# A change to a kernel

A Trainium2 kernel in raw Bass. Each change is traced through the code before it is run; then its result is given, and at the end why.

## The inputs

From the reference program:

~~~python
D_MODEL = 2048
BATCH = 1
SEQ = 256
DEPTH = 1
DEC_BATCH = 8
DEC_SEQ = 4
PAST_LEN = 2048
PAGE_SIZE = 128
N_META = 16
D_ATTN = D_MODEL // 2
N_HEADS = 8
HEAD_DIM = D_ATTN // (2 * N_HEADS)
D_CONV = D_MODEL - D_ATTN
CONV_W = 31
D_FF = 4 * D_MODEL
D_IN = 3 * D_ATTN + 2 * D_CONV
Q_BLOCK = 128
EPS = 1e-6
NEG_INF = -1e30
kernel_name = "hymba_diffattn_conformer_step"
_drawn_inputs = setup_inputs
def setup_inputs(seed: int = 0) -> dict:
    key = jax.random.key(seed)
    ks = jax.random.split(key, 24)
    f32 = jnp.float32
    n_pages = PAST_LEN // PAGE_SIZE
    n_used = DEC_BATCH * n_pages
    n_phys = n_used + max(1, n_used // 4)
    nrm = lambda k, s, sc: jax.random.normal(k, s, f32) * sc
    page_table = jax.random.permutation(ks[5], n_phys)[:n_used].reshape(DEC_BATCH, n_pages).astype(jnp.int32)
    return {
        "x_prompt": nrm(ks[0], (BATCH, SEQ, D_MODEL), 1.0),
        "x_sample": nrm(ks[1], (DEC_BATCH, DEC_SEQ, D_MODEL), 1.0),
        "cache_k": nrm(ks[2], (DEPTH, n_phys, PAGE_SIZE, 2 * N_HEADS, HEAD_DIM), 1.0),
        "cache_v": nrm(ks[3], (DEPTH, n_phys, PAGE_SIZE, N_HEADS, 2 * HEAD_DIM), 1.0),
        "state_conv": nrm(ks[4], (DEPTH, DEC_BATCH, CONV_W - 1, D_CONV), 0.5),
        "page_table": page_table,
        "meta_tokens": nrm(ks[6], (N_META, D_MODEL), 1.0),
        "attn_norm": 1.0 + nrm(ks[7], (DEPTH, D_MODEL), 0.02),
        "w_in": nrm(ks[8], (DEPTH, D_MODEL, D_IN), D_MODEL ** -0.5),
        "q_norm": 1.0 + nrm(ks[9], (DEPTH, HEAD_DIM), 0.02),
        "k_norm": 1.0 + nrm(ks[10], (DEPTH, HEAD_DIM), 0.02),
        "lambda_q1": nrm(ks[11], (DEPTH, HEAD_DIM), 0.1),
        "lambda_k1": nrm(ks[12], (DEPTH, HEAD_DIM), 0.1),
        "lambda_q2": nrm(ks[13], (DEPTH, HEAD_DIM), 0.1),
        "lambda_k2": nrm(ks[14], (DEPTH, HEAD_DIM), 0.1),
        "attn_subln": 1.0 + nrm(ks[15], (DEPTH, 2 * HEAD_DIM), 0.02),
        "dw_w": nrm(ks[16], (DEPTH, CONV_W, D_CONV), CONV_W ** -0.5),
        "dw_b": nrm(ks[17], (DEPTH, D_CONV), 0.02),
        "conv_ln_g": 1.0 + nrm(ks[18], (DEPTH, D_CONV), 0.02),
        "conv_ln_b": nrm(ks[19], (DEPTH, D_CONV), 0.02),
        "w_out": nrm(ks[20], (DEPTH, D_ATTN + D_CONV, D_MODEL), (D_ATTN + D_CONV) ** -0.5),
        "mlp_norm": 1.0 + nrm(ks[21], (DEPTH, D_MODEL), 0.02),
        "w_up": nrm(ks[22], (DEPTH, D_MODEL, D_FF), D_MODEL ** -0.5),
        "w_down": nrm(ks[23], (DEPTH, D_FF, D_MODEL), D_FF ** -0.5),
    }
def setup_inputs(seed=0):
    import zlib
    import numpy as np
    out = dict(_drawn_inputs(seed))
    spreads = {}
    factors = {'q_norm': 4.788,
     'lambda_k2': 3.01,
     'attn_subln': 5.583,
     'dw_b': 3.783,
     'conv_ln_g': 6.409,
     'conv_ln_b': 7.408,
     'mlp_norm': 3.364}
    for name, (base, spread) in spreads.items():
        noise = np.random.default_rng([zlib.crc32(name.encode()), seed]).standard_normal(out[name].shape)
        drawn = base * np.exp(spread * noise) if base else spread * noise
        out[name] = __import__('jax').numpy.asarray(drawn.astype(out[name].dtype))
    for name, factor in factors.items():
        out[name] = (out[name] * factor).astype(out[name].dtype)
    return out
~~~

## The kernel

This version passes the check below. Parts that the changes do not touch are left out, as marked.

~~~python
from contextlib import ExitStack
import concourse.bass as bass
import concourse.mybir as mybir
F32 = mybir.dt.float32
F32R = mybir.dt.float32r
I32 = mybir.dt.int32
ALU = mybir.AluOpType
ACT = mybir.ActivationFunctionType
AX = mybir.AxisListType.X
ds = bass.ds
P = 128
EPS = 1e-6
NEG_INF = -1e30
LAMBDA_INIT = 0.2
N_META = 16
SEQ = 256
N_SEQ = 8
DEC = 4
N_SMP = N_SEQ * DEC
T_P = N_META + SEQ
T = T_P + N_SMP
T_OUT = T - N_META
# ... lines 23 to 28 left out
TAPS = 31
D_FF = 8192
D_IN = 3 * D_ATTN + 2 * D_CONV
N_PAGES = 16
VC = 512
MT = VC // P
CK = 2
NC = KT // CK
RAW = 4
SPL = 2
KR = 4
# ... lines 40 to 44 left out
PAST = N_PAGES * P
SG = 4
NG = N_PAGES // SG
# ... lines 48 to 52 left out
HB = 4
ATT_S = PAIR_V
CONV_S = 4
# ... lines 56 to 70 left out
NAT = [(0, 128), (128, 128), (256, 16), (T_P, N_SMP)]
def build_step(nc, x_prompt, x_sample, cache_k, cache_v, state_conv, page_table, meta_tokens,
# ... lines 73 to 76 left out
    with ctx:
        def sb(name, shape, dt=F32):
            return ctx.enter_context(nc.sbuf_tensor(name, shape, dt))
# ... lines 80 to 86 left out
        def sem(name):
            return ctx.enter_context(nc.semaphore(name))
        ident = sb("ident", [P, P])
        ones = sb("ones", [P, P])
        new_mask = sb("new_mask", [N_SMP, N_SEQ, DEC])
# ... lines 92 to 99 left out
        pages_sb = sb("pages_sb", [1, N_SEQ * N_PAGES], I32)
# ... lines 101 to 109 left out
        (v_nat, k_nat, prob, probT, causal), (a_hi, a_lo) = aliased(
            [("v_nat", [P, 4, D_ATTN], F32), ("k_nat", [P, 4, D_ATTN], F32), ("prob", [P, 2, T_P], F32),
# ... lines 112 to 116 left out
        (x_nat, st_nat), (y_nat, y_smp), (page,) = aliased(
            [("x_nat", [P, 3, D], F32), ("st_nat", [120, 2, D_CONV], F32)],
            [("y_nat", [P, 2, D], F32), ("y_smp", [N_SMP, D], F32)],
# ... lines 120 to 124 left out
        pT = sb("pT", [P, N_PAGES, SC])
        s_rows = sb("s_rows", [SC, PAST + N_SMP])
# ... lines 127 to 133 left out
        s_cur = sb("s_cur", [N_SMP, SC])
        o_rows = sb("o_rows", [SC, 4 * P])
        s_new = sb("s_new", [N_SMP, N_SEQ, N_H, QC])
# ... lines 137 to 144 left out
        v_st = flat_tmp[:, 2 * SEQ:2 * SEQ + 3 * P].rearrange("p (i d) -> p i d", d=P)
        sq_st = flat_tmp[:, 7 * P:9 * P]
        acc = ctx.enter_context(nc.psum_tensor("acc", [P, MT, 512], F32))
# ... lines 148 to 167 left out
        acc_free = sem("acc_free")
# ... lines 169 to 183 left out
        exp_ok = sem("exp_ok")
        sel_v = sem("sel_v")
        pt_mm = sem("pt_mm")
        pt_a = sem("pt_a")
        pt_d = sem("pt_d")
        an_mm = sem("an_mm")
        sn_t = sem("sn_t")
        sn_a = sem("sn_a")
        an_ok = sem("an_ok")
        pv_mm = sem("pv_mm")
        or_ok = sem("or_ok")
        ex_mm = sem("ex_mm")
        o_ok = sem("o_ok")
        gate_e = sem("gate_e")
# ... lines 198 to 204 stand in the diff
        st_ok = sem("st_ok")
        zq_ok = sem("zq_ok")
        pa_s = sem("pa_s")
        pa_max = sem("pa_max")
        pa_exp = sem("pa_exp")
        pa_v = sem("pa_v")
        pa_t = sem("pa_t")
        pa_tc = sem("pa_tc")
        pa_o = sem("pa_o")
        pa_oc = sem("pa_oc")
        nw_m = sem("nw_m")
        nw_v = sem("nw_v")
        sub_sq = sem("sub_sq")
        sub_mm = sem("sub_mm")
        sub_rt = sem("sub_rt")
        sub_v = sem("sub_v")
        cv_p = sem("cv_p")
        cv_s = sem("cv_s")
# ... lines 223 to 249 left out
        def w_chunk(w, row, col):
            return w[ds(row, CK * P), ds(col, VC)].rearrange("(k p) n -> p k n", p=P)
        block = ctx.enter_context(nc.Block())
        @block.sync
        def _(sp):
# ... lines 255 to 259 left out
            def load_page(s, j, keys, wait=None):
                r = sp.value_load(pages_sb[0:1, ds(N_PAGES * s + j, 1)], min_val=0, max_val=n_phys - 1)
                src = k_pages if keys else v_pages
                slot = j % KR + (0 if keys else KR)
                if wait:
                    sp.wait_ge(*wait)
                sp.dma_start(page[:, slot], src[ds(r, 1)].rearrange("a p n -> p (a n)"))\
                  .then_inc(page_in[slot], 16)
            xp = x_prompt[0]
            sp.dma_start(x_nat[0:N_META, 0, :], meta_tokens).then_inc(x_in[0], 16)
            sp.dma_start(x_nat[N_META:P, 0, :], xp[0:P - N_META, :]).then_inc(x_in[0], 16)
            sp.dma_start(x_nat[:, 1, :], xp[P - N_META:2 * P - N_META, :]).then_inc(x_in[1], 16)
            sp.dma_start(x_nat[0:16, 2, :], xp[2 * P - N_META:SEQ, :]).then_inc(x_in[2], 16)
# ... lines 273 to 286 left out
            def body(ks, vs, n, nxt=None, first=False):
                for j in range(N_PAGES + 2):
                    if ks is not None and j < N_PAGES:
                        load_page(ks, j, True, None if first and j < KR else (kT_mm[1], N_PAGES * ks + j - KR + 1))
                    if vs is not None and j >= 2:
                        i = j - 2
                        load_page(vs, i, False, (pv_mm, KR + N_PAGES * vs + i - KR + 1))
                    if n is not None and j % 2 == 1 and j < N_PAGES:
# ... lines 295 to 337 left out
        def _(pool):
            def row(v):
                return v.rearrange("(a n) -> a n", n=P)
            pool.dma_start(vec_nat[V_ATTN:V_ATTN + 16, :], row(attn_norm[0])).then_inc(small_in, 16)
            pool.dma_start(vec_nat[V_MLP:V_MLP + 16, :], row(mlp_norm[0])).then_inc(small_in, 16)
            pool.dma_start(vec_nat[V_DWB:V_DWB + 8, :], row(dw_b[0])).then_inc(small_in, 16)
            pool.dma_start(vec_nat[V_LNG:V_LNG + 8, :], row(conv_ln_g[0])).then_inc(small_in, 16)
            pool.dma_start(vec_nat[V_LNB:V_LNB + 8, :], row(conv_ln_b[0])).then_inc(small_in, 16)
            pool.dma_start(vec_nat[V_SUB:V_SUB + 1, :], attn_subln).then_inc(small_in, 16)
            for half in range(2):
                pool.dma_start(vec_nat[V_Q:V_Q + 1, HD * half:HD * (half + 1)], q_norm).then_inc(small_in, 16)
                pool.dma_start(vec_nat[V_K:V_K + 1, HD * half:HD * (half + 1)], k_norm).then_inc(small_in, 16)
# ... lines 350 to 355 left out
            pool.affine_select(out=ident[:], in_=ident[:], compare_op=ALU.not_equal, fill=1.0, base=0,
                               pattern=[[-1, P]], channel_multiplier=1).then_inc(consts, 1)
            pool.affine_select(out=new_mask[:], in_=new_mask[:], compare_op=ALU.is_ge, fill=NEG_INF, base=0,
# ... lines 359 to 364 left out
            pool.affine_select(out=new_mask[:], in_=new_mask[:], compare_op=ALU.is_ge, fill=NEG_INF, base=0,
# ... lines 366 to 369 left out
            pool.affine_select(out=pick[:], in_=pick[:], compare_op=ALU.not_equal, fill=1.0, base=0,
                               pattern=[[-DEC, 2], [-QC, N_H], [-1, DEC]], channel_multiplier=1).then_inc(consts, 1)
            for b in range(2):
                for s in range(4):
                    pool.dma_start(st_nat[30 * s:30 * (s + 1), b, :], st[4 * b + s]).then_inc(state_in, 16)
            pool.dma_start(cw_nat[:, :], dw_w[0]).then_inc(state_in, 16)
            pool.dma_start(pages_sb[0:1, :], page_table.rearrange("s (a n) -> a (s n)", a=1)).then_inc(pages_in, 16)
            for i, v in enumerate((lambda_q1, lambda_q2, lambda_k1, lambda_k2)):
                pool.dma_start(lam_in[0:1, i, :], v).then_inc(state_in, 16)
            kp = k_prompt[0, 0].rearrange("t h d -> t (h d)")
            vp = v_prompt[0, 0].rearrange("t h d -> t (h d)")
            ks = k_sample[0].rearrange("b t h d -> (b t) (h d)")
            vs = v_sample[0].rearrange("b t h d -> (b t) (h d)")
            for s in range(N_SEQ):
# ... lines 384 to 391 stand in the diff
            pool.wait_ge(acc_ok, MT * Q_V)
            pool.memset(causal[:], 0.0).then_inc(causal_ok, 1)
            pool.wait_ge(causal_ok, 1)
            pool.affine_select(out=causal[:], in_=causal[:], compare_op=ALU.is_ge, fill=NEG_INF, base=0,
# ... lines 396 to 403 stand in the diff
                    .then_inc(kc_out, 16)
            pool.wait_ge(gate_v, 24)
            pool.wait_ge(set_v, 9)
            pool.tensor_copy(ext[:, :, :, TAPS - 1:], z[:, 24:32, PAD + T_P:ZW].rearrange("p c (s t) -> p c s t", t=DEC))\
                .then_inc(cv_s, 1)
            full = [P, 8, N_SEQ, DEC]
            bias = vec[:, V_DWB:V_DWB + 8].unsqueeze(2).unsqueeze(3).to_broadcast(full)
            pool.wait_ge(nat_mm, 8)
            pool.tensor_copy(c_smp, bias).then_inc(cv_s, 1)
            for j in range(TAPS):
                tap = taps[:, :, j:j + 1].unsqueeze(3).to_broadcast(full)
                pool.wait_ge(cv_s, 2 + 2 * j)
                pool.tensor_tensor(c_prod[:], ext[:, :, :, j:j + DEC], tap, ALU.mult).then_inc(cv_s, 1)
# ... lines 417 to 419 left out
        def _(pe):
# ... lines 421 to 424 left out
            def products(n, kt, hi, lo, c0, width, tile=None):
                slot = kt // CK % SPL
                if kt % CK == 0:
                    pe.wait_ge(lo_ok, RAW + NC * n + kt // CK + 1)
                for m in range(MT):
                    if kt == 0:
                        pe.wait_ge(acc_free, MT * n + m + 1)
                    wh = w_hi[:, slot, kt % CK, P * m:P * (m + 1)]
                    wl = w_lo[:, slot, kt % CK, P * m:P * (m + 1)]
                    t = kt if tile is None else tile
                    ah, al = hi[:, t, c0:c0 + width], lo[:, t, c0:c0 + width]
                    out = acc[:, m, 0:width]
# ... lines 437 to 441 left out
                    elif kt % CK == CK - 1 and m == MT - 1:
# ... lines 443 to 448 left out
            for kt in range(KT):
                if kt >= 4:
                    pe.wait_ge(x_kept, kt - 3)
                for t, (t0, n) in enumerate(TOK):
                    last = transpose(acc[:, kt % 4, t0:t0 + n], x_nat[0:n, t, P * kt:P * (kt + 1)],
# ... lines 454 to 456 left out
            for kt in range(KT):
# ... lines 458 to 473 left out
                if kt == 8:
                    pe.wait_ge(set_v, 14)
                    for t, (t0, n) in enumerate(TOK):
# ... lines 477 to 487 left out
            for h in range(N_H):
                for i in range(2):
                    rows = slice(HD * i, HD * (i + 1))
                    last = mm(aux[0:N_SMP, i, 0:N_SEQ * N_H * DEC].rearrange("p (s h t) -> p s h t", h=N_H, t=DEC)[:, :, h, :],
                              z[rows, 8 + h, PAD + T_P:PAD + T],
                              z[rows, h, PAD + T_P:PAD + T].rearrange("p (s t) -> p s t", t=DEC), start=True, stop=True)
# ... lines 494 to 498 left out
            def turn_keys(s, j):
                pe.wait_ge(page_in[j % KR], 16 * (NG * s + j // KR + 1))
                for half in range(2):
                    pe.wait_ge(kT_ok[half], N_PAGES * s + j + 1)
                    for h in range(4):
                        last = transpose(aux[:, half, P * h:P * (h + 1)],
                                         page[:, j % KR, P * (4 * half + h):P * (4 * half + h + 1)], ident[:])
                    last.then_inc(kT_mm[half], 1)
            def score(s, j):
                pe.wait_ge(kT_ok[0], 1 + N_PAGES * s + j + 1)
                pe.wait_ge(kT_ok[1], 1 + N_PAGES * s + j + 1)
# ... lines 510 to 517 left out
            def turn_probs(s, half):
                if half == 0:
# ... lines 520 to 522 left out
                for g in (2 * half, 2 * half + 1):
# ... lines 524 to 529 left out
            def new_keys(vs, ks):
                if vs is not None:
# ... lines 532 to 535 left out
                    mm(aux[0:N_SMP, 3, SC:SC + N_H * DEC], s_rows[:, PAST:PAST + N_SMP],
                       pick_s[:].rearrange("p a c t -> p (a c t)"), start=True, stop=True).then_inc(an_mm, 1)
                if ks is not None:
                    pe.wait_ge(qc_ok, 3 * (ks + 1))
                    pe.sem_inc(pe_go, 1)
                    transpose(aux[0:SC, 3, 0:N_SMP], s_cur[:], ident[0:N_SMP, 0:N_SMP]).then_inc(sn_t, 1)
            def values(s, j, keys):
# ... lines 543 to 547 left out
                for half in range(2):
                    rows = slice(SC // 2 * half, SC // 2 * (half + 1))
                    last = mm(aux[rows, 3, :], pT[:, j, rows], page[:, KR + j % KR, 512 * half:512 * (half + 1)],
                              start=(j == 0), stop=(j == N_PAGES - 1))
                last.then_inc(pv_mm, 1)
            def body(ks, vs, n, middle=None, end=None, finish=None):
                for j in range(N_PAGES):
# ... lines 555 to 570 left out
                if middle:
                    middle(N_PAGES)
                if ks is not None:
                    score(ks, N_PAGES - 1)
                if vs is not None:
                    values(vs, N_PAGES - 2, ks is not None)
                    values(vs, N_PAGES - 1, ks is not None)
                    if finish:
                        finish()
                    pe.wait_ge(or_ok, vs + 1)
                    for c in range(4):
                        last = mm(aux[:, 3, 0:N_H * DEC].rearrange("p (a c t) -> p a c t", a=2, c=4)[:, :, c, :],
                                  o_rows[:, P * c:P * (c + 1)], pick_s[:, :, c, :], start=True, stop=True)
                    last.then_inc(ex_mm, 1)
            body(0, None, ATT_FIRST)
            with pe.Fori(0, PAIR_V) as s:
                body(s + 1, s, s + ATT_FIRST + 1)
            pe.wait_ge(acc_free, MT * (Q_V + 1))
            b = 0
            for base, parts in ((16, NAT), (8, NAT), (24, ((T_P - 32, 32), (T_P, N_SMP)))):
                if base == 24:
                    pe.wait_ge(gate_v, 24)
# ... lines 593 to 606 stand in the diff
                pe.wait_ge(st_ok, 4 * (h + 1))
                pe.wait_ge(pa_exp, 1 + 2 * u)
                pe.sem_inc(pe_go, 1)
                for i in range(2):
                    for k0, k1 in ((0, nk - P), (nk - P, nk)):
                        mm(acc[:, i, k0:k1], q_st[:, i, P * blk:P * (blk + 1)],
                           z[:, ds(8 + h, 1), PAD + k0:PAD + k1].rearrange("p a t -> p (a t)"),
                           start=True, stop=(k0 == 0))
                    mm(acc[:, i, nk - P:nk], ident[:], causal[:], start=False, stop=True).then_inc(pa_s, 1)
            def key_tiles(blk):
                return [(0, P), (P, P), (2 * P, N_META)] if blk else [(0, P), (P, N_META)]
            def p_turn(u, blk):
                pe.wait_ge(pa_v, 4 * (u + 1))
                pe.wait_ge(pa_tc, 1 + 2 * u)
                for i, (k0, n) in enumerate(key_tiles(blk)):
                    last = transpose(acc[0:n, 2, P * i:P * (i + 1)], prob[:, 0, k0:k0 + n], ident[:])
                last.then_inc(pa_t, 1)
            def p_out(u, h, blk):
                tiles = key_tiles(blk)
                pe.wait_ge(pa_tc, 1 + 2 * (u + 1))
                pe.wait_ge(pa_oc, 1 + u)
                pe.wait_ge(sub_rt, 1 + h)
                for i, (k0, n) in enumerate(tiles):
                    last = mm(acc[:, 3, 0:P], v_st[0:n, i, :], probT[0:n, i, :],
                              start=(i == 0), stop=(i == len(tiles) - 1))
                last.then_inc(pa_o, 1)
            def sub_sum(h):
                pe.wait_ge(sub_sq, h + 1)
                mm(acc[:, 3, P:3 * P], ones[:], sq_st, start=True, stop=True).then_inc(sub_mm, 1)
            with pe.Fori(ATT_S, ATT_S + 2) as s:
                u0, h0 = 2 * HB * (s - ATT_S), HB * (s - ATT_S)
                def middle(j):
                    if j % 2 == 0 and j >= 2:
                        k = j // 2 - 1
                        p_out(u0 + k, h0 + k // 2, k % 2)
                def end(j):
                    k = j // 2
                    if j % 2 == 0:
                        p_score(u0 + k, h0 + k // 2, k % 2)
                    else:
                        p_turn(u0 + k, k % 2)
                        if j % 4 == 1 and j > 1:
                            sub_sum(h0 + j // 4 - 1)
                body(s + 1, s, None, middle, end)
                sub_sum(h0 + HB - 1)
            def layer_sums(j):
                if j == 3:
                    pe.wait_ge(cv_s, CV_S)
                    pe.wait_ge(cv_p, 8 * TAPS)
                    pe.wait_ge(pa_exp, 1 + 4 * N_H)
                    for c in range(8):
                        last = mm(acc[:, 0, 0:T_OUT], ones[:], z[:, 16 + c, 0:T_OUT], start=(c == 0), stop=(c == 7))
                    last.then_inc(ln_mm, 1)
                if j in (6, 7):
                    for c in range(4 * (j - 6), 4 * (j - 5)):
                        pe.wait_ge(ln_sq, c + 1)
                        last = mm(acc[:, 1, 0:T_OUT], ones[:], tmp[:, c % 4, 0:T_OUT], start=(c == 0), stop=(c == 7))
                        last.then_inc(ln_mm, 1)
            body(N_SEQ - 1, N_SEQ - 2, None, end=layer_sums)
            def new_values(j):
                if j == 3:
                    pe.wait_ge(an_ok, N_SEQ)
                    for h in range(N_H):
                        last = mm(aux[:, 1, 0:N_SEQ * N_H * DEC].rearrange("p (s h t) -> p s h t", h=N_H, t=DEC)[:, :, h, :],
                                  v_nat[0:N_SMP, 0, P * h:P * (h + 1)], a_new[:, :, DEC * h:DEC * (h + 1)],
# ... lines 672 to 715 left out
            for g in range(4):
                pe.wait_ge(acc_free, MT + MT * (MLP_V0 + N_QTR * QTR_N - DOWN_N + g + 1))
                for i, (t0, n) in enumerate(((N_META, P), (N_META + P, P), (T_P, N_SMP))):
# ... lines 719 to 730 left out
        def _(act):
            fn = nc.scalar.activation
            def hi(n, j):
                act.wait_ge(raw_in[j % RAW], 16 * (NC // RAW * n + j // RAW + 1))
                free(act, n, j)
                nc.scalar.copy(w_hi[:, j % SPL], raw[:, j % RAW]).then_inc(hi_ok, 1)
# ... lines 737 to 740 left out
            act.sem_inc(pa_exp, 1)
# ... lines 742 to 752 left out
            for t, (_, n) in enumerate(TOK):
# ... lines 754 to 763 left out
            with act.Fori(1, ATT_FIRST) as n:
                for m in range(MT):
                    act.wait_ge(acc_free, MT + MT * (n - 1) + m + 1)
                    act.wait_ge(nrm_v, 1 + 2 * MT * (n - 1))
                    fn(tmp[:, m, :], z[:, ds(MT * (n - 1) + m, 1), PAD:ZW].rearrange("p a t -> p (a t)"),
# ... lines 769 to 780 left out
            def body(ks, vs, n, beside=None, after=None):
                def group(g):
                    act.wait_ge(sc_mm, 2 + N_PAGES * ks + SG * (g + 1))
                    if vs is not None:
                        act.wait_ge(pt_mm, NG * vs + g + 1)
                    nc.scalar.copy(s_rows[:, SG * P * g:SG * P * (g + 1)], aux[0:SC, 2, :]).then_inc(s_ev, 1)
                for j in range(N_PAGES):
                    if ks is not None:
                        act.wait_ge(kT_mm[0], N_PAGES * ks + j + 1)
                        act.wait_ge(sc_mm, N_PAGES * ks + j + 1)
                        nc.scalar.copy(kT[:, j % 2, 0:4, :], aux[:, 0, :].rearrange("p (h k) -> p h k", h=4))\
                            .then_inc(kT_ok[0], 1)
                    if ks is not None and n is None:
                        act.wait_ge(kT_mm[1], N_PAGES * ks + j + 1)
                        act.wait_ge(sc_mm, N_PAGES * ks + j + 1)
                        nc.scalar.copy(kT[:, j % 2, 4:8, :], aux[:, 1, :].rearrange("p (h k) -> p h k", h=4))\
                            .then_inc(kT_ok[1], 1)
                    if vs is not None and j == 0:
                        act.wait_ge(pt_mm, NG * vs + 2)
                        nc.scalar.copy(pT[:, 0:8, :], aux[:, 3, :].rearrange("p (j c) -> p j c", c=SC)).then_inc(pt_a, 1)
# ... lines 801 to 809 left out
                if beside:
                    beside(N_PAGES)
                if n is not None:
                    hi(n + 1, 1)
                if ks is not None:
                    group(NG - 1)
                    act.wait_ge(nm_ok, ks + 1)
                    for g in range(NG + 1):
                        keys = s_rows[:, SG * P * g:SG * P * (g + 1)] if g < NG else s_rows[:, PAST:PAST + N_SMP]
                        act.wait_ge(s_ev, 1 + NG * (ks + 1))
                        act.wait_ge(sn_a, ks + 1)
                        fn(keys, keys, ACT.Exp, bias=neg_max[:, 0:1], accum_out=s_sum[:, g:g + 1]).then_inc(exp_ok, 1)
                if after:
                    after()
            body(0, None, ATT_FIRST)
            with act.Fori(0, Z_VISITS - ATT_FIRST - 1) as s:
                body(s + 1, s, s + ATT_FIRST + 1)
            with act.Fori(Z_VISITS - ATT_FIRST - 1, PAIR_V) as s:
                n = s + ATT_FIRST + 1
                body(s + 1, s, n)
                for m in range(MT):
                    act.wait_ge(acc_free, MT + MT * n + m + 1)
                    fn(tmp[:, m, :], tmp[:, m, :], ACT.Exp, scale=-1.0).then_inc(gate_e, 1)
            b = 0
# ... lines 834 to 846 stand in the diff
                                   z[rows, ds(h, 1), PAD + N_META:PAD + T_P].rearrange("p a t -> p (a t)"))\
                        .then_inc(st_ok, 1)
                nc.scalar.copy(v_st[:, 0:2, :], v_nat[:, 1:3, ds(P * h, P)]).then_inc(st_ok, 1)
                nc.scalar.copy(v_st[0:N_META, 2, :], v_nat[0:N_META, 3, ds(P * h, P)]).then_inc(st_ok, 1)
# ... lines 851 to 857 stand in the diff
                full = blk + 1
                act.wait_ge(pa_t, u + 1)
                nc.scalar.copy(probT[:, 0:full, :], acc[:, 2, 0:P * full].rearrange("p (a q) -> p a q", q=P))\
                    .then_inc(pa_tc, 1)
                nc.scalar.copy(probT[0:N_META, full, :], acc[0:N_META, 2, P * full:P * (full + 1)]).then_inc(pa_tc, 1)
            def sub_square(h):
                act.wait_ge(pa_oc, 1 + 2 * (h + 1))
                act.sem_inc(act_go, 1)
                fn(sq_st, z[:, ds(h, 1), PAD + N_META:PAD + T_P].rearrange("p a t -> p (a t)"), ACT.Square)\
                    .then_inc(sub_sq, 1)
            def sub_root(h):
                act.wait_ge(sub_mm, h + 1)
                sqrt(sq_st, acc[:, 3, P:3 * P], P).then_inc(sub_rt, 1)
            with act.Fori(ATT_S, ATT_S + 2) as s:
                u0, h0 = 2 * HB * (s - ATT_S), HB * (s - ATT_S)
                def attend(j):
                    k = j // 2
                    if j % 2 == 0:
                        if j:
                            p_copy(u0 + k - 1, (k - 1) % 2)
                        if j % 4 == 2 and j > 2:
                            sub_root(h0 + j // 4 - 1)
                        if j % 4 == 0 and j < N_PAGES:
                            stage(h0 + j // 4)
                    else:
# ... lines 883 to 890 stand in the diff
                if j in (5, 7):
                    for c in range(2 * (j - 5), 2 * (j - 5) + 4):
                        act.wait_ge(ln_v, c + 1)
                        if c >= 4:
                            act.wait_ge(ln_mm, 1 + c - 3)
                        fn(tmp[:, c % 4, 0:T_OUT], z[:, 16 + c, 0:T_OUT], ACT.Square).then_inc(ln_sq, 1)
                if j == 8:
                    act.wait_ge(ln_mm, 9)
                    sqrt(rstd[:, 0:T_OUT], acc[:, 1, 0:T_OUT], D_CONV).then_inc(ln_rt, 1)
                if 10 <= j < 14:
                    for c in (2 * (j - 10), 2 * (j - 10) + 1):
                        act.wait_ge(ln_n, 1 + 2 * (c + 1))
                        if c >= 4:
                            act.wait_ge(ln_s, 3 * (c - 3))
                        fn(tmp[:, c % 4, 0:T_OUT], z[:, 16 + c, 0:T_OUT], ACT.Exp, scale=-1.0).then_inc(ln_e, 1)
            body(N_SEQ - 1, N_SEQ - 2, None, layer_norm)
            def round_conv(j):
                if j == 2:
# ... lines 909 to 911 left out
                    for c in range(8):
                        nc.scalar.copy(a_hi[:, 8 + c, 0:T_OUT], z[:, 16 + c, 0:T_OUT]).then_inc(a_hi_ok, 1)
            body(None, N_SEQ - 1, None, round_conv)
            act.wait_ge(nw_v, 1)
            fn(flat_tmp[:, 0:2 * P].rearrange("p (h t) -> p h t", h=N_H), z[:, 0:8, PAD + T_P:ZW], ACT.Square)\
# ... lines 917 to 920 left out
            def round_heads(j):
                if j < 7:
                    for h in (2 * (j - 3), 2 * (j - 3) + 1):
                        act.wait_ge(sub_v, 2 * N_H + 2)
                        nc.scalar.copy(a_hi[:, h, 0:T_OUT], z[:, h, PAD + N_META:ZW]).then_inc(a_hi_ok, 1)
# ... lines 926 to 933 left out
            def squares(n, i0):
                for m in range(MT):
                    act.wait_ge(acc_free, MT + MT * n + m + 1)
                    act.wait_ge(x2_mm, 1 + i0)
                    fn(tmp[:, m, 0:T_OUT], xT[:, ds(i0 + m, 1), N_META:T].rearrange("p a t -> p (a t)"), ACT.Square)\
                        .then_inc(x2_sq, 1)
            def operand(kt):
                fn(a_hi[:, kt, 0:T_OUT], xT[:, kt, N_META:T], ACT.Copy, scale=vec[:, V_MLP + kt:V_MLP + kt + 1])\
# ... lines 942 to 955 left out
            def up(n, q, u, between=None):
                visit(n, between=between, pre=2)
                for m in range(MT):
# ... lines 959 to 964 left out
                    nc.scalar.copy(h_hi[:, ds(MT * u + m, 1), :].rearrange("p a t -> p (a t)"),
# ... lines 966 to 986 left out
            for b in range(0, 12, 2):
                g, i = b // 3, b % 3
                n = P if i < 2 else N_SMP
                dst = y_nat[:, i, VC * g:VC * (g + 1)] if i < 2 else y_smp[:, VC * g:VC * (g + 1)]
                act.wait_ge(y_mm, b + 1)
                nc.scalar.copy(dst, aux[0:n, b % 4, :]).then_inc(y_a, 1)
        @block.vector
        def _(dve):
# ... lines 995 to 999 left out
            dve.sem_inc(pa_oc, 1)
# ... lines 1001 to 1006 left out
            def take(n, dst, plain=None):
                for m in range(MT):
                    dve.wait_ge(acc_ok, MT * n + m + 1)
                    v.tensor_tensor(dst(m), acc[:, m, 0:T], rstd[:], ALU.mult).then_inc(acc_free, 1)
            def z_tile(i):
                return z[:, ds(i, 1), PAD:ZW].rearrange("p a t -> p (a t)")
            dve.wait_ge(set_t, 1)
            v.tensor_copy(vec[:], aux[:, 0, 0:N_VEC]).then_inc(set_v, 1)
            for kt in range(KT):
                dve.wait_ge(x_turned, kt + 1)
                v.tensor_copy(xT[:, kt, :], acc[:, kt % 4, 0:T]).then_inc(x_kept, 1)
# ... lines 1018 to 1048 left out
            for t, (_, n) in enumerate(TOK):
# ... lines 1050 to 1060 left out
            with dve.Fori(1, ATT_FIRST) as n:
# ... lines 1062 to 1069 left out
                for m in range(MT):
                    dve.wait_ge(nrm_v, done + m + 1)
                    i = MT * (n - 1) + m
                    v.scalar_tensor_tensor(z_tile(i), z_tile(i), qk_gain[:, ds(i, 1)], tmp[:, m, :],
# ... lines 1074 to 1081 left out
            for i in range(2):
                v.tensor_tensor(s_new[:, :, :, DEC * i:DEC * (i + 1)],
                                aux[0:N_SMP, i, 0:N_SEQ * N_H * DEC].rearrange("p (s h t) -> p s h t", h=N_H, t=DEC),
                                new_mask[:].unsqueeze(2).to_broadcast([N_SMP, N_SEQ, N_H, DEC]), ALU.add)\
# ... lines 1086 to 1096 left out
            def conv_tap(base, i, ch, j):
                def tile(t, c0):
                    return z[:, ds(t, 1), c0:c0 + SEQ].rearrange("p a t -> p (a t)")
                src, dst = tile(24 + ch, 2 + j), tile(16 + ch, 0)
                w = taps[:, ds(ch, 1), j:j + 1].rearrange("p a t -> p (a t)")
                if j == 0:
                    v.tensor_scalar(dst, src, w, vec[:, ds(V_DWB + ch, 1)], ALU.mult, ALU.add).then_inc(cv_p, 1)
                else:
                    v.scalar_tensor_tensor(dst, src, w, dst, ALU.mult, ALU.add).then_inc(cv_p, 1)
            def body(ks, vs, n, beside=None, finish=None):
# ... lines 1107 to 1110 left out
                if ks is not None:
                    dve.wait_ge(sc_mm, 2 + N_PAGES * ks)
                    if vs is not None:
                        dve.wait_ge(sn_t, ks)
                    for i in range(2):
                        rows = slice(HD * i, HD * (i + 1))
                        v.tensor_copy(q_cur[rows, :].rearrange("p (h c) -> p h c", h=N_H)[:, :, DEC * i:DEC * (i + 1)],
                                      z[rows, 0:8, ds(PAD + T_P + DEC * ks, DEC)]).then_inc(qc_ok, 1)
                    v.tensor_copy(s_cur[:], s_new[:, ds(ks, 1)].rearrange("p a h c -> p (a h c)")).then_inc(qc_ok, 1)
                for j in range(N_PAGES):
                    if ks is not None and n is not None:
                        dve.wait_ge(kT_mm[1], N_PAGES * ks + j + 1)
                        dve.wait_ge(sc_mm, N_PAGES * ks + j + 1)
                        v.tensor_copy(kT[:, j % 2, 4:8, :], aux[:, 1, :].rearrange("p (h k) -> p h k", h=4))\
                            .then_inc(kT_ok[1], 1)
                    if j == 1:
                        if vs is not None:
# ... lines 1128 to 1133 left out
                            v.tensor_copy(a_new[:, ds(vs, 1)].rearrange("p a c -> p (a c)"),
                                          aux[0:N_SMP, 3, SC:SC + N_H * DEC]).then_inc(an_ok, 1)
                        if ks is not None:
                            dve.wait_ge(sn_t, ks + 1)
                            v.tensor_copy(s_rows[:, PAST:PAST + N_SMP], aux[0:SC, 3, 0:N_SMP]).then_inc(sn_a, 1)
# ... lines 1139 to 1147 left out
                if beside:
                    beside(N_PAGES)
                if ks is not None:
                    group(NG - 1)
                    dve.wait_ge(sn_a, ks + 1)
                    v.tensor_reduce(s_max[:, NG:NG + 1], s_rows[:, PAST:PAST + N_SMP], AX, ALU.max).then_inc(s_mx, 1)
# ... lines 1154 to 1159 left out
                if vs is not None:
                    dve.wait_ge(pv_mm, KR + N_PAGES * (vs + 1))
                    v.tensor_copy(o_rows[:], aux[0:SC, 3, :]).then_inc(or_ok, 1)
                    dve.wait_ge(ex_mm, vs + 1)
                    v.tensor_copy(o_cache[:, ds(vs, 1), :].rearrange("p a c -> p (a c)"), aux[:, 3, 0:N_H * DEC])\
# ... lines 1165 to 1178 left out
                body(s + 1, s, s + ATT_FIRST + 1, finish=lambda: take_z(s + ATT_FIRST + 1))
            with dve.Fori(Z_VISITS - ATT_FIRST - 1, PAIR_V) as s:
                n = s + ATT_FIRST + 1
                body(s + 1, s, n, finish=lambda: take(n, lambda m: tmp[:, m, :]))
                g0 = 3 * MT * (n - Z_VISITS)
                for m in range(MT):
                    dve.wait_ge(gate_e, MT * (n - Z_VISITS) + m + 1)
                    v.tensor_scalar(tmp[:, m, :], tmp[:, m, :], 1.0, None, ALU.add).then_inc(gate_v, 1)
                for m in range(MT):
                    dve.wait_ge(gate_v, g0 + m + 1)
                    v.reciprocal(tmp[:, m, :], tmp[:, m, :]).then_inc(gate_v, 1)
                for m in range(MT):
                    dve.wait_ge(gate_v, g0 + MT + m + 1)
                    t = z_tile(24 + MT * (n - Z_VISITS) + m)
# ... lines 1193 to 1205 stand in the diff
                    dve.wait_ge(pa_s, 2 * u + i + 1)
                    v.tensor_reduce(pstat[:, i:i + 1], acc[:, i, 0:nk], AX, ALU.max, negate=True).then_inc(pa_max, 1)
            def p_diff(u, blk):
                nk = N_META + P * (blk + 1)
                p1, p2 = prob[:, 0, 0:nk], prob[:, 1, 0:nk]
                dve.wait_ge(pa_exp, 1 + 2 * (u + 1))
                v.reciprocal(pstat[:, 2:4], pstat[:, 2:4]).then_inc(pa_v, 1)
                dve.wait_ge(pa_v, 4 * u + 1)
                v.tensor_tensor(pstat[:, 3:4], pstat[:, 3:4], neg_lam[:], ALU.mult).then_inc(pa_v, 1)
                v.tensor_scalar(p1, p1, pstat[:, 2:3], None, ALU.mult).then_inc(pa_v, 1)
                dve.wait_ge(pa_v, 4 * u + 3)
                v.scalar_tensor_tensor(p1, p2, pstat[:, 3:4], p1, ALU.mult, ALU.add).then_inc(pa_v, 1)
            def p_take(u, h, blk):
                c0 = PAD + N_META + P * blk
                dve.wait_ge(pa_o, u + 1)
                v.tensor_copy(z[:, ds(h, 1), c0:c0 + P].rearrange("p a t -> p (a t)"), acc[:, 3, 0:P]).then_inc(pa_oc, 1)
            def sub_norm(h):
                o = z[:, ds(h, 1), PAD + N_META:PAD + T_P].rearrange("p a t -> p (a t)")
                dve.wait_ge(sub_rt, 1 + h + 1)
                v.reciprocal(sq_st, sq_st).then_inc(sub_v, 1)
                dve.wait_ge(sub_v, 2 * h + 1)
                v.scalar_tensor_tensor(o, o, vec[:, V_SUB:V_SUB + 1], sq_st, ALU.mult, ALU.mult).then_inc(sub_v, 1)
            with dve.Fori(ATT_S, ATT_S + 2) as s:
                u0, h0 = 2 * HB * (s - ATT_S), HB * (s - ATT_S)
                work = iter([(i, i // CONV_S, i % CONV_S) for i in range(CONV_S * TAPS)])
                base = CONV_S * TAPS * (s - ATT_S)
                def conv(count):
                    for _ in range(count):
                        item = next(work, None)
                        if item:
                            i, j, c = item
                            if i >= CONV_S:
                                dve.wait_ge(cv_p, base + i - CONV_S + 1)
                            conv_tap(base, i, CONV_S * (s - ATT_S) + c, j)
# ... lines 1240 to 1255 stand in the diff
            def layer_norm(j):
                if j == 4:
                    dve.wait_ge(ln_mm, 1)
                    for c in range(8):
                        v.scalar_tensor_tensor(conv_t[c], acc[:, 0, 0:T_OUT], -1.0 / D_CONV, conv_t[c],
                                               ALU.mult, ALU.add).then_inc(ln_v, 1)
                if j == 9:
                    dve.wait_ge(ln_rt, 1)
                    v.reciprocal(rstd[:, 0:T_OUT], rstd[:, 0:T_OUT]).then_inc(ln_n, 1)
                    dve.wait_ge(ln_n, 1)
                    for c in range(8):
                        v.scalar_tensor_tensor(conv_t[c], conv_t[c], vec[:, V_LNG + c:V_LNG + c + 1],
                                               rstd[:, 0:T_OUT], ALU.mult, ALU.mult).then_inc(ln_n, 1)
                        dve.wait_ge(ln_n, 1 + 2 * c + 1)
# ... lines 1270 to 1290 left out
            o_smp = z[:, 0:8, PAD + T_P:ZW]
# ... lines 1292 to 1304 left out
            def rest_heads(j):
                if j < 7:
                    for h in (2 * (j - 3), 2 * (j - 3) + 1):
                        rest(8 + h, h, z[:, h, PAD + N_META:ZW])
            def add_x(n, i0):
                for m in range(MT):
                    x = xT[:, ds(i0 + m, 1), N_META:T].rearrange("p a t -> p (a t)")
                    dve.wait_ge(acc_ok, MT * n + m + 1)
                    v.tensor_tensor(x, x, acc[:, m, 0:T_OUT], ALU.add).then_inc(acc_free, 1)
# ... lines 1314 to 1324 left out
            def operand(kt):
                dve.wait_ge(a_hi_ok, 2 * KT + kt + 1)
                v.scalar_tensor_tensor(a_lo[:, kt, 0:T_OUT], xT[:, kt, N_META:T], vec[:, V_MLP + kt:V_MLP + kt + 1],
# ... lines 1328 to 1338 left out
            def up(n, q, u, between=None):
                def take_up():
                    for m in range(MT):
                        dve.wait_ge(acc_ok, MT * n + m + 1)
                        v.scalar_tensor_tensor(tmp[:, m, 0:T_OUT], acc[:, m, 0:T_OUT], 0.0, rstd[:, 0:T_OUT],
                                               ALU.max, ALU.mult).then_inc(acc_free, 1)
                visit(n, take_up, between=between, pre=2)
                for m in range(MT):
# ... lines 1347 to 1349 left out
                    t = lambda h: h[:, ds(MT * u + m, 1), :].rearrange("p a t -> p (a t)")
# ... lines 1351 to 1375 left out
            for b in range(1, 12, 2):
                g, i = b // 3, b % 3
                n = P if i < 2 else N_SMP
# ... lines 1379 to 1384 left out
_OUTS = [(1, SEQ, D), (N_SEQ, DEC, D), (1, 1, T_P, 2 * N_H, HD), (1, 1, T_P, N_H, 2 * HD),
         (1, 1, TAPS - 1, D_CONV), (1, N_SEQ, DEC, 2 * N_H, HD), (1, N_SEQ, DEC, N_H, 2 * HD),
         (1, N_SEQ, TAPS - 1, D_CONV)]
def kernel(**inputs):
# ... lines 1389 to 1397 left out
    for i, shape in enumerate(_OUTS):
# ... lines 1399 to 1402 left out
~~~

## The check

Each version is built for the chip and then run in the instruction-level simulator with its race detector on. The run must end, and the outputs must be finite and agree with the reference within bounds. A version can fail by a data race, a semaphore race, a deadlock, NaN or inf, wrong values, a read of memory that it has not written, or a refusal by the build. The simulator fills memory that was never written with NaN and refuses most reads of bytes that still belong to an earlier tile.

## Change 1, to the kernel above

~~~diff
--- before.py
+++ after.py
@@ -198,7 +198,6 @@
         gate_v = sem("gate_v")
         nat_mm = sem("nat_mm")
         nat_a = sem("nat_a")
-        nat_d = sem("nat_d")
         lam_v = sem("lam_v")
         lam_a = sem("lam_a")
         lam_m = sem("lam_m")
@@ -384,8 +383,7 @@
                 pool.dma_start(conv_sample[0, s, 0:TAPS - 1 - DEC, :], st[s, DEC:TAPS - 1, :]).then_inc(kc_out, 16)
             def store(which, buf, prompt, smp, signal):
                 for i, (t0, n) in enumerate(NAT):
-                    pool.wait_ge(nat_a, 4 * which + i + 1)
-                    pool.wait_ge(nat_d, 4 * which + i + 1)
+                    pool.wait_ge(nat_a, 2 * (4 * which + i + 1))
                     dst = prompt[t0:t0 + n, :] if i < 3 else smp
                     slot = i if which else (i + 1) % 4
                     pool.dma_start(dst, buf[0:n, slot, :]).then_inc(signal, 16)
@@ -396,8 +394,7 @@
                                pattern=[[-1, P]], channel_multiplier=1).then_inc(causal_ok, 1)
             store(0, v_nat, vp, vs, v_out)
             store(1, k_nat, kp, ks, kc_out)
-            pool.wait_ge(nat_a, 10)
-            pool.wait_ge(nat_d, 10)
+            pool.wait_ge(nat_a, 20)
             pool.dma_start(conv_prompt[0, 0], k_nat[64 - (TAPS - 1):64, 2, :]).then_inc(kc_out, 16)
             for s in range(N_SEQ):
                 pool.dma_start(conv_sample[0, s, TAPS - 1 - DEC:TAPS - 1, :], k_nat[32 + DEC * s:32 + DEC * s + DEC, 3, :])\
@@ -593,14 +590,13 @@
                 for t0, n in parts:
                     for half in range(2):
                         if b >= 4:
-                            pe.wait_ge(nat_a if b % 2 == 0 else nat_d, (b - 4) // 2 + 1)
+                            pe.wait_ge(nat_a, b - 3)
                         for h in range(4):
                             last = transpose(acc[0:n, b % 4, P * h:P * (h + 1)],
                                              z[:, base + 4 * half + h, PAD + t0:PAD + t0 + n], ident[:])
                         last.then_inc(nat_mm, 1)
                         b += 1
-            pe.wait_ge(nat_a, 10)
-            pe.wait_ge(nat_d, 10)
+            pe.wait_ge(nat_a, 20)
             pe.wait_ge(causal_ok, 2)
             def p_score(u, h, blk):
                 nk = N_META + P * (blk + 1)
@@ -834,13 +830,14 @@
             for base, row, parts in ((16, 0, NAT), (8, 0, NAT), (24, 32, ((T_P - 32, 32), (T_P, N_SMP)))):
                 for i, (_, n) in enumerate(parts):
                     buf, slot = (v_nat, (i + 1) % 4) if base == 16 else (k_nat, i if base == 8 else i + 2)
-                    act.wait_ge(nat_mm, b + 1)
-                    nc.scalar.copy(buf[row:row + n, slot, 0:512], acc[0:n, b % 4, :]).then_inc(nat_a, 1)
-                    b += 2
+                    for half in range(2):
+                        act.wait_ge(nat_mm, b + 1)
+                        nc.scalar.copy(buf[row:row + n, slot, 512 * half:512 * (half + 1)], acc[0:n, b % 4, :])\
+                            .then_inc(nat_a, 1)
+                        b += 1
             def stage(h):
                 act.wait_ge(zq_ok, 1)
                 act.wait_ge(pa_oc, 1 + 2 * h)
-                act.wait_ge(nat_d, 4)
                 for i in range(2):
                     rows = slice(HD * i, HD * (i + 1))
                     nc.scalar.copy(q_st[rows, i, :],
@@ -851,7 +848,7 @@
             def p_exp(u, blk):
                 nk = N_META + P * (blk + 1)
                 for i in range(2):
-                    act.wait_ge(pa_max, 2 * (u + 1))
+                    act.wait_ge(pa_max, 2 * u + i + 1)
                     fn(prob[:, i, 0:nk], acc[:, i, 0:nk], ACT.Exp, bias=pstat[:, i:i + 1],
                        accum_out=pstat[:, 2 + i:3 + i]).then_inc(pa_exp, 1)
             def p_copy(u, blk):
@@ -883,8 +880,9 @@
                         p_exp(u0 + k, k % 2)
                         if j % 4 == 1 and j > 1:
                             sub_square(h0 + j // 4 - 1)
+                    if j == N_PAGES:
+                        sub_square(h0 + HB - 1)
                 def last_head():
-                    sub_square(h0 + HB - 1)
                     sub_root(h0 + HB - 1)
                 body(s + 1, s, None, attend, last_head)
             def layer_norm(j):
@@ -1193,13 +1191,6 @@
                     v.tensor_tensor(t, t, tmp[:, m, :], ALU.mult).then_inc(gate_v, 1)
             dve.wait_ge(gate_v, 24)
             v.memset(q_st, 0.0).then_inc(zq_ok, 1)
-            b = 0
-            for base, row, parts in ((16, 0, NAT), (8, 0, NAT), (24, 32, ((T_P - 32, 32), (T_P, N_SMP)))):
-                for i, (_, n) in enumerate(parts):
-                    buf, slot = (v_nat, (i + 1) % 4) if base == 16 else (k_nat, i if base == 8 else i + 2)
-                    dve.wait_ge(nat_mm, b + 2)
-                    v.tensor_copy(buf[row:row + n, slot, 512:1024], acc[0:n, (b + 1) % 4, :]).then_inc(nat_d, 1)
-                    b += 2
             def p_max(u, blk):
                 nk = N_META + P * (blk + 1)
                 for i in range(2):
@@ -1240,16 +1231,17 @@
                 def attend(j):
                     k = j // 2
                     if j % 2 == 0:
-                        conv(4)
+                        conv(2)
                         if j:
                             p_take(u0 + k - 1, h0 + (k - 1) // 2, (k - 1) % 2)
                         if j % 4 == 2 and j > 2:
                             sub_norm(h0 + j // 4 - 1)
-                        conv(4)
+                        conv(6)
                     else:
                         p_max(u0 + k, k % 2)
-                        conv(8)
+                        conv(2)
                         p_diff(u0 + k, k % 2)
+                        conv(6)
                 body(s + 1, s, None, attend)
                 sub_norm(h0 + HB - 1)
             conv_t = [z[:, 16 + c, 0:T_OUT] for c in range(8)]
~~~

### Trace

1. The hunks, in order.
- a. Semaphore `nat_d` is removed.
- b. Pool `store` waits `nat_a >= 2*(4*which+i+1)`; reads `v_nat`, `k_nat`.
- c. Pool waits `nat_a >= 20` before the conv stores from `k_nat` slots 2, 3.
- d. PE transposes into `acc` bank `b % 4` wait `nat_a >= b - 3`; the wait after the loop is `nat_a >= 20`.
- e. ACT copies both halves, 20 copies, `nat_a` +1 each; `stage` loses `wait_ge(nat_d, 4)`.
- f. `p_exp` waits `pa_max >= 2u+i+1` instead of `2(u+1)`; banks 0/1, `pstat`.
- g. ACT `sub_square(h0+HB-1)` moves from `last_head` into `attend(N_PAGES)`; `sq_st`, `z`, `pa_oc`.
- h. The DVE copy loop goes, with its `nat_mm` waits.
- i. DVE `conv` calls are split 2+6 around `p_take` and `p_diff`; `z` tiles 16 to 31, `cv_p`.

2. Counts on `nat_a`. Parts number 4+4+2 = 10, two halves each, so b runs 0..19 on PE and ACT. ACT alone increments `nat_a`, and the ScalarE queue is strict FIFO per the Trainium skill, "PSUM — Partial Sum Buffer".
- PE b=4 overwrites bank 0 and waits 1: copy 0. b=11 waits 8: copy 7, bank 3. b=19 waits 16: copy 15, bank 3.
- ACT copy b waits `nat_mm >= b+1`. While it reads bank b%4, PE can write only b+1..b+3, other banks, since b+4 needs `nat_a >= b+1`.
- Pool which=0, i=0 waits 2 (copies 0, 1); which=1, i=0 waits 10 (copies 8, 9); i=3 waits 16. The final 20 equals the total.
- A ScalarE fp32 read of PSUM into SBUF columns 512:1024 is legal; `v_nat` rows hold D_ATTN = 1024.
Ring depth and totals agree.

3. Waits lost with `nat_d`. In `stage`, `wait_ge(nat_d, 4)` ordered DVE's writes of `v_nat[..., 512:1024]` before ACT's `copy(v_st[:, 0:2, :], v_nat[:, 1:3, ds(P * h, P)])`. ACT now writes both halves itself. Is the same-engine read-after-write covered, with ACT never waiting on `nat_a`? ACT copy b=11 waits `nat_mm >= 12`; PE's transpose 11 waited `nat_a >= 8`. So all eight `v_nat` copies are complete before ACT copy 11 starts, and `stage` comes later on that queue. The chain through PE closes it, for both halves.

4. Waits lost with the DVE block: `dve.wait_ge(nat_mm, b + 2)` up to 20. These put every PE read of `z[:, base + 4*half + h, ...]` before DVE's later writes. `conv_tap` writes `tile(16 + ch, 0)`, which is `z[:, 16+ch, 0:SEQ]`. PE transposes b=0..7 (base 16) read `z[:, 16..23, PAD+t0 : PAD+t0+n]`. With `src = tile(24 + ch, 2 + j)` and 31 taps, output token 16 needs token -14 at column 2, which gives PAD = 16; the columns overlap. Pool shows the hazard is real: it waits `nat_mm >= 8` before writing `c_smp`.

5. Is DVE's first `conv_tap` ordered after those transposes? DVE's sequence after the gate loop:
- `dve.wait_ge(gate_v, 24)`, then `memset(q_st)`.
- `body(s + 1, s, None, attend)` with s = ATT_S = PAIR_V, ks = PAIR_V+1, vs = PAIR_V.
- The printed head waits are `sc_mm >= 2 + 16*ks` and `sn_t >= ks`. PE's last `score` and `new_keys` of sequence ks-1 = PAIR_V run in the final trip of `pe.Fori(0, PAIR_V)`, before the transposes. `sn_t` counts sequences 0..PAIR_V, which is ks. Both are met before transpose 0.
- In the j loop the `kT_mm[1]` wait needs `n is not None`; n is None. The `sn_t >= ks+1` wait comes only at j == 1.
- `attend(0)` starts with `conv(2)`: i=0, 1, tap 0, ch 0 and 1, no `cv_p` wait as i < CONV_S. They write `z[:, 16, 0:256]` and `z[:, 17, 0:256]`. `p_take` is skipped at j=0, and `conv(6)` then writes tiles 18 and 19.
- The first wait on `pa_s`, which PE raises only after `nat_a >= 20`, is in `p_max` at j=1.
Lines 1107 to 1110 and 1139 to 1147, which hold the start of DVE's `body` and the `beside(j)` call, are left out.

6. The PE side. Transpose b=0 reads tiles 16..19 at columns 16..143 after `pe.wait_ge(acc_free, MT * (Q_V + 1))`. DVE raises `acc_free` in `take`, before the gate arithmetic and before any conv write. b=2 reads the same tiles at columns 144..271; b=4 reads 272..287, beyond the conv's 0:256. So PE does not wait for the conv writes, and on the printed lines DVE does not wait for the transposes. The write of `z[:, 16, 0:256]` and PE's reads at b=0 and b=2 have no order either way. In time PE probably reads first, since DVE has twelve gate ops ahead of it, but no semaphore states that: a write-after-read race on SBUF.

7. `p_exp`. ACT i=0 of unit u now starts at `pa_max >= 2u+1`, while DVE's second reduce reads `acc[:, 1]`. ACT reads bank 0, DVE bank 1; `acc` is [P, MT, 512] fp32, one 2 KiB bank per index, so no collision. ACT reads `pstat[:, 0]` and writes `pstat[:, 2]`; DVE writes `pstat[:, 1]`. Is `pstat[:, 2]` free from unit u-1's `p_diff`? `tensor_scalar(p1, p1, pstat[:, 2:3])` completes before `wait_ge(pa_v, 4u+3)`, which precedes the reduce. The last `scalar_tensor_tensor` reads `p1`, `p2` and `pstat[:, 3]`; PE's `p_turn` waits `pa_v >= 4u` for it before `p_score(u)`, and the reduce waits `pa_s`. `prob[:, 0]` was read by `p_turn(u-1)`, ahead of `p_score(u)` in matmul order. u=0 waits 1, 2; u=15 waits 31, 32, the total. Covered.

8. The moved `sub_square(h0+3)` waits `pa_oc >= 1 + 2*(h0+4)`: 9 on the first trip. DVE reaches 9 at `p_take` in `attend(16)`, needing `pa_o` from PE's `middle(16)`, which needs `pa_tc` from `p_copy`, issued just before in ACT's `attend(16)`, and `sub_rt >= 1+h`, given at j=14. Does a cycle form, as ACT's `group(NG - 1)` now comes after? DVE's `beside(N_PAGES)` precedes its own `group(NG - 1)`, and PE's `middle(N_PAGES)` precedes the last `score`. No cycle appears among printed waits. `sq_st` is last read by `sub_norm(h0+2)` at DVE j=14; `p_diff` at j=15 raises `pa_v` later, and `p_take` at 16 later still on the same queue. Square of head h0+3 is held by the `pa_oc` wait as in `last_head`.

9. Conv split: 8 taps per j in both parities, 124 items, exhausted at j=15. Each tap with i >= 4 waits `cv_p >= base+i-3`, its own channel's previous tap. The conv tiles 16..31 are disjoint from `p_take`'s tiles 0..7.

10. Weighing. The `nat_a` counts, `p_exp` and the `sub_square` move close. The removed DVE loop carried the only printed order between PE's reads of `z` tiles 16..19 and DVE's first conv writes, and the missing edge exists on every schedule. The residual doubt is a wait in the omitted DVE lines. The forecast is a data race on `z[:, 16]`, reported at the first `conv_tap`.

Verdict before the run: it fails with a data race (chance of passing: 27 in 100).

### Result

The version failed with a data race.

~~~text
RaceCondition: Single-core race (core 0)
WRITE(z) without proper synchronization with prior op READ(z) which is PE instruction #3527, but this WRITE is only synchronized with PE instructions through #3526.
Prior Instruction I-5047 :  PE Matmult wait:S[acc_free]>=44 out=[dt.float32@acc_set:[[2048, 128], [1, 128]]] in=[dt.float32@ident_set:[[128, 128], [1, 128]], dt.float32@z_set+5136:[[10240, 128], [1, 128]]] start_tensor_calc=True stop_tensor_calc=True is_transpose=True tile_size=(128, 128) tile_position=(0, 0) 
Current Instruction I-12156 : DVE TensorScalarPtr out=[dt.float32@z_set:R[DVE_tmp_12154][[10240, 128], [1, 256]]] in=[dt.float32@z_set:R[DVE_tmp_12165][[10240, 128], [1, 256]], dt.float32@taps_set:R[DVE_tmp_12171][[248, 128], [1, 1]], dt.float32@vec_set:R[DVE_tmp_12177][[59, 128], [1, 1]]] op0=AluOpType.mult reverse0=False op1=AluOpType.add reverse1=False apply_transpose=False is_tensor_scalar_addr=False is_scalar_tensor_tensor=False is_tensor_tensor_scan=False negate_second_output=False  update:S[cv_p]++1
~~~

## Trying a fix

Step 6 found it: the prior PE Matmult, which waits `acc_free>=44`, reads `z_set+5136`, tile 16 at column 16 (320 per tile); the current DVE TensorScalarPtr is `conv_tap`. DVE needs `nat_mm >= 8`: transposes b=0..7 read every tile either trip's convolution writes.

~~~diff
--- before.py
+++ after.py
@@ -1192,4 +1192,5 @@
             dve.wait_ge(gate_v, 24)
             v.memset(q_st, 0.0).then_inc(zq_ok, 1)
+            dve.wait_ge(nat_mm, 8)
             def p_max(u, blk):
                 nk = N_META + P * (blk + 1)
~~~

`nat_mm >= 8` puts all base-16 transposes before either trip's `conv_tap` writes. Those transposes need ACT copies and no later DVE work, so no cycle forms; `zq_ok` is raised before the wait. Reads at bases 8 and 24 touch tiles that the convolution does not write. The remaining risk is a second fault in the moved `sub_square` or `p_exp`, or in left-out lines, which the first race hid. Chance of passing: 87 in 100.

The patched version passed the check.

The patched version passed, not run on a chip, so the wait cures the race and the change's hunks stay. The cause's "DVE needs `nat_mm >= 8`" is looser than it must be: 3 would do. The first trip writes columns 0:256 of tiles 16..19, which only transposes b=0 and b=2 read there, since b=4 and b=6 read from column 272 on. Before the second trip writes tiles 20..23, DVE has waited for `pa_s` in `p_max`, and PE raises it only after all the transposes. DVE's start beside b=3..7 is given up. A wait before the first `conv` call would also serve. No hunk was tested alone.

## Why change 1 failed

The rule: a write needs a semaphore chain from each earlier read of the same bytes by another engine. Before the change, `dve.wait_ge(nat_mm, b + 2)` in DVE's copy loop gave the `conv_tap` writes that chain.

A chip is exposed too. The Trainium skill, "Trainium Architecture — The Big Picture", states that engines synchronize only through semaphores and that unsynchronized access to the same memory is a real hazard. A late transpose would carry conv values into `v_nat`.

The trace in hindsight. Steps 4 to 6 decided it.

Step 5 says `conv(6)` "then writes tiles 18 and 19". Items i=2..7 write tiles 18, 19, then 16, 17, 18, 19.

Step 7 names the wrong count for the wait in unit u-1's `p_diff`: it is `pa_v >= 4u - 1`. The wait for 4u + 3 is in unit u's `p_diff`, after the reduce. The step's conclusion holds.

The message confirms step 4's inferred PAD = 16. It also settles the doubt of steps 5 and 10: no omitted DVE line orders the write after the transpose. The patched version passed, so the check found no second fault behind the race.

These points rested on left-out lines:
- Step 4: where `c_smp` lies.
- Step 5: where `new_keys` and `beside(j)` are called, and the start value of `sc_mm`.
- Step 8: the start value of `sub_rt`.

Step 6's "PE probably reads first" is a guess that no run on a chip tested.

To carry over. When work is moved off an engine, list the waits that leave with it. Test each later write of that engine against the reads and writes those waits had ordered, and each later read against the writes. Here the waits for PE's PSUM output also proved that PE had finished reading the SBUF tiles that DVE overwrites next.
